# A change to a kernel

A Trainium2 kernel in raw Bass. Each change is traced through the code before it is run; then its result is given, and at the end why.

## The inputs

From the reference program:

~~~python
D_MODEL = 1024
BATCH = 1
SEQ = 512
DEPTH = 1
N_META = 16
EPS = 1e-6
ATT_HEADS = 8
ATT_HEAD_DIM = 64
ATT_WIDTH = ATT_HEADS * ATT_HEAD_DIM
Q_BLOCK = 128
HGRN_HEADS = 8
HGRN_K = 128
HGRN_V = 128
HGRN_KEY_WIDTH = HGRN_HEADS * HGRN_K
HGRN_WIDTH = HGRN_HEADS * HGRN_V
HGRN_CHUNK = 64
N_GROUPS = 4
EXPERTS_PER_GROUP = 8
N_EXPERTS = N_GROUPS * EXPERTS_PER_GROUP
TOP_K = 2
EXPERT_FF = 512
MOE_BLOCK = 128
IN_SIZES = (ATT_WIDTH, ATT_WIDTH, ATT_WIDTH, ATT_HEADS, HGRN_KEY_WIDTH, HGRN_KEY_WIDTH, HGRN_WIDTH, HGRN_WIDTH, D_MODEL, D_MODEL)
IN_WIDTH = sum(IN_SIZES)
D_FF = 2816
FOURIER_GROUPS = 8
FOURIER_GROUP_DIM = 64
D_FOURIER = FOURIER_GROUPS * FOURIER_GROUP_DIM
D_SCONV = 512
SCONV_WIDTH = 3
DN_HEADS = 4
DN_HEAD_DIM = 128
D_DN = DN_HEADS * DN_HEAD_DIM
DN_CONV_WIDTH = 3
CHUNK = 64
N_BRANCH = 3
PROJ_SIZES = (D_FOURIER, 3 * D_SCONV, 3 * D_DN, D_DN, 2 * DN_HEADS, 2 * DN_HEADS, N_BRANCH * D_MODEL)
_drawn_inputs = setup_inputs
def setup_inputs(seed=0):
    out = dict(first_inputs(seed))
    for name, value in second_inputs(seed + 1).items():
        if name != "x":
            out[name + "_2"] = value
    return out
def setup_inputs(seed=0):
    import zlib
    import numpy as np
    out = dict(_drawn_inputs(seed))
    spreads = {}
    factors = {'hgrn_norm_w': 3.416, 'b_router_group': 6.093, 'b_router_expert': 4.662, 'dn_norm_2': 3.91}
    for name, (base, spread) in spreads.items():
        noise = np.random.default_rng([zlib.crc32(name.encode()), seed]).standard_normal(out[name].shape)
        drawn = base * np.exp(spread * noise) if base else spread * noise
        out[name] = jnp.asarray(drawn.astype(out[name].dtype))
    for name, factor in factors.items():
        out[name] = (out[name] * factor).astype(out[name].dtype)
    return out
~~~

## The kernel

This version passes the check below. Parts that the changes do not touch are left out, as marked.

~~~python
from contextlib import ExitStack
import numpy as np
import concourse.bass as bass
from concourse import mybir
F32 = mybir.dt.float32
F32R = mybir.dt.float32r
I32 = mybir.dt.int32
U32 = mybir.dt.uint32
ALU = mybir.AluOpType
ACT = mybir.ActivationFunctionType
AX = mybir.AxisListType.X
MUL, ADD, SUB, MAX = ALU.mult, ALU.add, ALU.subtract, ALU.max
D, NM, S, L = 1024, 16, 512, 528
HF = 264
FF, NE, EFF = 2816, 32, 512
# ... lines 16 to 22 stand in the diff
SLOT = 2048
NSLOT = 4
BIG = 1e30
SETS = {"log": "natural_log_exp_and_others", "exp": "exp_and_others", "sigmoid": "sigmoid_and_others",
        "silu": "silu_and_others"}
HOLDS = {ACT.Ln: ("log",), ACT.Exp: ("log", "exp"), ACT.Tanh: ("exp", "sigmoid", "silu"), ACT.Sigmoid: ("sigmoid",),
# ... lines 29 to 34 left out
    at, n = {}, 0
    for name, w in widths.items():
        at[name] = n
        n += w
    return at, n
VEC, NVEC = offsets(VECW)
CON, NCON = offsets(CONW)
# ... lines 42 to 85 left out
        self.sem, self.base, self.n, self.engine = sem, base, 0, engine
    def next(self):
        self.n += 1
        return self.sem
# ... lines 90 to 92 left out
    def at(self, n):
        return self.sem, self.base + n
    def last(self):
        return self.sem, self.base + self.n
class Signals:
    def __init__(self, nc):
        self.nc, self.idle, self.open, self.count = nc, {}, [], 0
    def take(self, engine, name):
        idle = self.idle.setdefault(engine, [])
        if idle:
            sem, base = idle.pop(0)
        else:
            self.count += 1
            sem, base = self.nc.alloc_semaphore(f"{engine}_{name}{self.count}"), 0
# ... lines 107 to 109 left out
    def pe(self, name):
        return self.take("pe", name)
    def dve(self, name):
        return self.take("dve", name)
    def act(self, name):
        return self.take("act", name)
# ... lines 116 to 121 left out
    def close(self, kept=()):
        for s in self.open:
            if s not in kept:
                self.idle[s.engine].append((s.sem, s.base + s.n))
        self.open = list(kept)
class K:
    def __init__(self, nc, a, out):
        self.nc, self.a, self.out = nc, a, out
        self.P, self.V, self.A, self.G, self.SP = nc.tensor, nc.vector, nc.scalar, nc.gpsimd, nc.sync
        self.sig = Signals(nc)
        self.ps = nc.alloc_psum_tensor("ps", [128, 8, 512], F32).ap()
# ... lines 133 to 136 left out
        self.places, self.loads, self.idle_landed, self.sent_early = [], 0, [], []
        self.lend(*self.both("ring", [128, NSLOT, SLOT]))
        sb = self.sb
        con, vec = sb("con", [128, NCON]), sb("vec", [128, NVEC])
        self.con_all, self.vec_all = con, vec
        self.con = {n: con[:, CON[n]:CON[n] + w] for n, w in CONW.items()}
        self.vec = {n: vec[:, VEC[n]:VEC[n] + w] for n, w in VECW.items()}
# ... lines 144 to 147 left out
        self.sq, self.rb = sb("sq", [128, 2, L]), sb("rb", [128, L])
        self.fin, self.eps2 = sb("fing", [128, 2, 8]), sb("eps2", [128, 1])
        self.ones, self.eps, self.warm = sb("o1", [128, 128]), sb("eps", [128, 1]), sb("warm", [128, 1])
# ... lines 151 to 153 left out
    def both(self, name, shape, st=None):
        at = -(-self.nc.sbuf_base // 32) * 32
        x = st.enter_context(self.nc.sbuf_tensor(name, shape, F32)).ap() if st else self.sb(name, shape)
        return x, self.nc.alloc_sbuf_tensor_at(name + "r", shape, F32R, offset=at).ap()
    def at(self, name, shape, offset, dt=F32):
        return self.nc.alloc_sbuf_tensor_at(name, shape, dt, offset=offset).ap()
    def high(self, st, name):
        self.uh = st.enter_context(self.nc.sbuf_tensor(name, [128, 8, L], F32R)).ap()
    def mm(self, out, lhsT, rhs, start, stop):
        return self.P.matmul(out, lhsT, rhs, start=start, stop=stop, skip_group_check=True)
# ... lines 164 to 166 left out
    def table(self, func, prefer=None):
        if self.set not in HOLDS[func]:
            self.set = prefer or HOLDS[func][0]
            self.A.preload_act_table_set(SETS[self.set])
    def wide(self, b, p=128):
        return self.ps[0:p, b:b + 2, 0:HF]
    def take(self, *banks):
        for value in dict.fromkeys(v for b in banks for v in self.until[b]):
            self.P.wait_ge(*value)
        for b in banks:
            self.until[b] = ()
    def give(self, banks, *values):
        for b in banks:
            self.until[b] = values
    def busy(self, b, n):
        self.take(b)
        for _ in range(n):
            self.mm(self.ps[:, b, 0:128], self.ones, self.ones, True, True)
    def pair(self, n=3):
        b = 2 * (self.turn % n)
        self.turn += 1
        self.take(b, b + 1)
        return b
    def lend(self, more, rounded, *free, last=False):
        for i in range(more.shape[1]):
            self.slots.append((more[:, i, :], rounded[:, i, :]))
            sem, n = self.idle_landed.pop(0) if self.idle_landed else (
                self.nc.alloc_semaphore(f"weights{len(self.landed)}"), 0)
            self.landed.append(sem)
            self.landings.append(n)
            self.reuse.append(free)
            self.order.insert(len(self.order) if last else i, len(self.slots) - 1)
    def early(self, more, rounded, src, *free):
        for value in free:
            self.SP.wait_ge(*value)
        sem, n = self.idle_landed.pop(0) if self.idle_landed else (
            self.nc.alloc_semaphore(f"early{len(self.sent_early)}"), 0)
        self.SP.dma_start(more, src).then_inc(sem, 16)
        self.sent_early.append(((more, rounded), sem, n + 16))
    def adopt(self, *readers_done):
        place = self.sent_early.pop(0)
        self.places.append(place)
        self.loads += 1
        self.slots.append(place[0])
        self.landed.append(place[1])
# ... lines 212 to 217 stand in the diff
        self.idle_landed += [(self.landed[s], self.landings[s]) for s in range(first, first + n)]
    def load(self, src, n, *readers_done):
        s = self.order.pop(0)
        self.order.append(s)
        for value in self.reuse[s]:
            self.SP.wait_ge(*value)
        self.SP.dma_start(self.slots[s][0][:, 0:n], src).then_inc(self.landed[s], 16)
        self.reuse[s] = readers_done
        self.landings[s] += 16
        self.places.append((self.slots[s], self.landed[s], self.landings[s]))
        self.loads += 1
    def chunk(self, i):
        return self.places[i][0][0]
    def rounded(self, i):
# ... lines 232 to 242 left out
def after(eng, *values):
    for sem, n in values:
        eng.wait_ge(sem, n)
# ... lines 246 to 270 left out
    ins = []
# ... lines 272 to 299 left out
class Norm:
    def __init__(self, k, r0, gathered=False):
        self.k, self.r0, self.n = k, r0, L - r0
        self.gathered = k.sig.dve("gathered") if gathered else None
        sig = k.sig
        self.square, self.sumsq, self.log, self.root = sig.act("square"), sig.pe("sumsq"), sig.act("log"), sig.act("root")
        self.scaled = sig.dve("scaled")
        self.sigs = [self.square, self.sumsq, self.log, self.root, self.scaled] + ([self.gathered] if gathered else [])
# ... lines 308 to 334 left out
    def gathered_pe(self, before=0, behind=0):
        k = self.k
        k.take(6, 7)
        k.busy(6, before)
        k.P.wait_ge(*self.gathered.at(7))
        for j, (c0, c1) in enumerate(split(0, self.n)):
            ins = k.mm(k.ps[:, 6 + j, 0:c1 - c0], k.ones, k.rb[:, c0:c1], True, True)
        ins.then_inc(self.sumsq.next(), 1)
        k.give((6, 7), self.log.at(1))
        if behind:
            k.busy(2 * (k.turn % 3), behind)
    def root_act(self, *values, sums=None):
        k, n = self.k, self.n
        src = k.wide(6) if n > 512 else k.ps[:, 6, 0:n]
        rb = k.rb[:, 0:n]
        k.table(ACT.Ln)
        after(k.A, *values)
        k.A.wait_ge(*(sums or self.sumsq.at(1 if self.gathered else 8)))
        k.A.activation(two(rb) if n > 512 else rb, src, ACT.Ln, bias=k.eps[:, 0:1], scale=1.0 / D).then_inc(
            self.log.next(), 1)
        k.A.wait_ge(*self.log.at(1))
        k.A.activation(rb, rb, ACT.Exp, scale=-0.5).then_inc(self.root.next(), 1)
# ... lines 357 to 361 left out
        k.V.scalar_tensor_tensor(out=out[:, m, self.r0:L], in0=x[:, m, self.r0:L], scalar=w[m],
                                 in1=k.rb[:, 0:self.n], op0=MUL, op1=MUL).then_inc(self.scaled.next(), 1)
# ... lines 364 to 369 left out
class Entry:
# ... lines 371 to 373 left out
        sig = k.sig
        self.parts = Parts(k, "e")
        self.square, self.log, self.root = sig.act("square"), sig.act("log"), sig.act("root")
        self.gathered, self.sumsq = sig.dve("gathered"), sig.pe("sumsq")
        self.sigs = [self.parts.high, self.parts.low, self.square, self.gathered, self.sumsq, self.log, self.root]
# ... lines 379 to 385 left out
        k.V.scalar_tensor_tensor(out=self.lo[:, m, c], in0=k.hT[:, m, c], scalar=self.gains[m],
                                 in1=self.hi[:, m, c].bitcast(F32), op0=MUL, op1=SUB).then_inc(self.parts.low.next(), 1)
# ... lines 388 to 407 left out
    def root_act(self):
        k, n = self.k, self.n
        rb = k.rb[:, 0:n]
        k.table(ACT.Ln)
        k.A.wait_ge(*self.sumsq.at(1))
        k.A.activation(two(rb) if n > 512 else rb, k.wide(6) if n > 512 else k.ps[:, 7, 0:n], ACT.Ln, bias=k.eps[:, 0:1],
                       scale=1.0 / D).then_inc(self.log.next(), 1)
        k.A.wait_ge(*self.log.at(1))
        k.A.activation(rb, rb, ACT.Exp, scale=-0.5).then_inc(self.root.next(), 1)
class Split:
    def __init__(self, k, name):
        self.k, self.place, self.size, self.before = k, [], [], {}
        self.cast, self.rest, self.used = k.sig.act("cast" + name), k.sig.dve("rest" + name), k.sig.pe("used" + name)
        self.sigs = [self.cast, self.rest, self.used]
    def load(self, src):
        k, n = self.k, src.shape[-1]
        self.place.append(k.loads)
        self.size.append(n)
        k.load(src, n, self.used.at(len(self.place)))
        return len(self.place) - 1
    def part(self, i):
        return self.k.chunk(self.place[i])[:, 0:self.size[i]]
# ... lines 430 to 446 left out
        self.before[i] = j
# ... lines 448 to 463 left out
        V, h = self.k.V, h.bitcast(F32)
# ... lines 465 to 487 left out
    def act(self, W):
        k = self.k
        for m in range(8):
            self.n.square_act(k.hT, m, k.ld_h[m // 2].last())
        W.cast_act(0)
        W.cast_act(1)
        self.n.root_act()
        for m in range(8):
            self.n.high_act(self.parts, m)
    def pe(self):
        for m in range(8):
            self.n.sum_pe(m)
        self.k.busy(0, 12)
# ... lines 501 to 512 left out
        self.ahead = None
        self.k, self.norm, self.parts, self.oaT = k, norm, parts, oaT
# ... lines 515 to 518 left out
        self.prob, self.probT = sb("P", [128, 3, L]), sb("PT", [128, 3, 5, 128])
        self.sm = sb("sm", [128, 3, 4])
        sig = k.sig
        self.forget = sig.pe("forget")
        self.score, self.turned, self.value = sig.pe("score"), sig.pe("turned"), sig.pe("value")
# ... lines 524 to 529 left out
        self.sigs = [self.value, self.o_out, self.turn_dve]
        self.W = Split(k, "a")
        k.lend(*k.both("amore", [128, 3, SLOT], st))
        self.bank = {}
# ... lines 534 to 540 left out
        k, P = self.k, self.k.P
# ... lines 542 to 575 left out
        P = k.P
# ... lines 577 to 584 left out
        k, P = self.k, self.k.P
# ... lines 586 to 599 left out
        k, P = self.k, self.k.P
# ... lines 601 to 608 left out
        k, P = self.k, self.k.P
# ... lines 610 to 623 left out
        k, A = self.k, self.k.A
# ... lines 625 to 630 left out
        A.activation(f1, f1, ACT.Exp, scale=-1.0).then_inc(g.next(), 1)
        A.wait_ge(*g.last())
        A.activation(f1, f1, ACT.Ln, bias=1.0).then_inc(g.next(), 1)
# ... lines 634 to 657 left out
        k, A, i = self.k, self.k.A, p % 2
# ... lines 659 to 674 left out
        k, V = self.k, self.k.V
# ... lines 676 to 715 left out
        k, V, i = self.k, self.k.V, p % 2
# ... lines 717 to 729 left out
class Branch:
    def __init__(self, k, st, oaT):
        self.k, self.oaT = k, oaT
        self.gt = st.enter_context(k.nc.sbuf_tensor("gt", [128, 2, S], F32)).ap()
        sig = k.sig
        self.prod = sig.pe("bprod")
        self.sigm, self.mixed = sig.act("bsigm"), sig.dve("bmixed")
        self.part, self.chunk, self.bank = {}, {}, {}
    def load(self, W, m):
        k = self.k
        self.W = W
        self.part[m] = W.load(k.a["w_oa"][m, :, 0:1024])
        self.chunk[m] = k.loads
        k.load(k.a["w_oa"][m, :, 1024:1536], 512, self.prod.at(m + 1))
    def pe(self, m, pair):
        k, P = self.k, self.k.P
# ... lines 746 to 764 left out
    def act(self, m):
        k, A, i = self.k, self.k.A, self.part[m]
        self.W.ahead_act(i)
        for _ in range(7):
            yield 1
        k.table(ACT.Tanh)
        A.wait_ge(*self.W.used.at(i + 1))
        A.activation(self.gt[:, m % 2, :], k.ps[:, self.bank["gate", m], :], ACT.Tanh,
                     scale=0.5).then_inc(self.sigm.next(), 1)
        for _ in range(4):
            yield 1
    def dve(self, m):
        k, V = self.k, self.k.V
# ... lines 778 to 784 left out
        V.scalar_tensor_tensor(out=k.hT[:, m, NM:L], in0=self.gt[:, m % 2, :], scalar=1.0,
                               in1=k.ps[:, self.bank["prod", m], :], op0=ADD, op1=MUL).then_inc(self.mixed.next(), 1)
# ... lines 787 to 797 left out
        part[n, h] = W.load(k.a["w_hg"][h, :, 1024 * x:1024 * x + 1024])
class Hgrn:
    def __init__(self, k, st, oh, branch, W, part, ahead):
        self.k, self.oh, self.branch, self.ahead = k, oh, branch, ahead
# ... lines 802 to 810 left out
        sig = k.sig
# ... lines 812 to 816 left out
        self.d_exp, self.kdt_out, self.o_sq, self.root = (sig.act(n) for n in ("hdexp", "hkdt", "hosq", "hroot"))
# ... lines 818 to 822 left out
        self.gn, self.fin, self.o_log = sig.dve("hgn"), sig.dve("hfin"), sig.act("holog")
        self.sigs = [self.fin, branch.mixed, branch.sigm, self.root]
        self.W, self.part = W, part
        self.bank = {}
        self.np = self.nr = 0
    def pair(self):
        b = 2 * (self.np % 2)
        self.np += 1
        self.k.take(b, b + 1)
        return b
# ... lines 833 to 848 left out
    def pe(self):
        fill = Fill()
        for h in range(10):
            fill.rest += ([self.project_pe(h)] if h < 8 else []) + [self.branch.pe(m, self.pair) for m in BESIDE[h]]
            for n in range(8 if h else 0):
                if h < 9:
                    self.level_pe(h - 1, n)
                fill(STEPS[h][0])
                if h >= 2:
                    self.output_pe(h - 2, n)
                fill(STEPS[h][1])
            fill(1000)
# ... lines 861 to 863 left out
        self.bank[n, h] = b = self.pair()
# ... lines 865 to 891 left out
        k, P, i = self.k, self.k.P, h % 2
# ... lines 893 to 917 left out
        k, P, i, i3 = self.k, self.k.P, h % 2, h % 3
# ... lines 919 to 944 left out
        A, lbv = self.k.A, self.lbv
# ... lines 946 to 977 left out
        k, A, i, i3 = self.k, self.k.A, h % 2, h % 3
# ... lines 979 to 1001 left out
        k, A, i3, b = self.k, self.k.A, h % 3, self.bank["vturn", h]
# ... lines 1003 to 1006 left out
        A, i = self.k.A, h % 2
# ... lines 1008 to 1020 left out
        k, A, i = self.k, self.k.A, h % 2
# ... lines 1022 to 1025 left out
        k, A, i = self.k, self.k.A, h % 2
# ... lines 1027 to 1029 left out
    def root_act(self, h):
        k, A = self.k, self.k.A
        k.table(ACT.Ln)
        A.wait_ge(*self.sum.at(h + 1))
        if h:
            A.wait_ge(*self.fin.at(h))
        rb = k.rb[:, 0:S]
        A.activation(rb, k.ps[:, self.bank["sum", h], :], ACT.Ln, bias=k.eps[:, 0:1], scale=1.0 / 128).then_inc(
            self.o_log.next(), 1)
        A.wait_ge(*self.o_log.last())
        A.activation(rb, rb, ACT.Exp, scale=-0.5).then_inc(self.root.next(), 1)
    def dve(self):
        k, V = self.k, self.k.V
# ... lines 1043 to 1072 left out
        k, V, W, i = self.k, self.k.V, self.W, h % 2
# ... lines 1074 to 1098 left out
    def level_dve(self, h, n):
        k, V, i = self.k, self.k.V, h % 2
        bb, kd = self.bb[:, i, :], self.kd[:, i, :]
        hs = 64 >> n
        if n < 7:
            nb = S // (2 * hs)
            blocks = lambda x: x.rearrange("p (n x) -> p n x", n=nb)
# ... lines 1106 to 1145 left out
        src = k.ps[:, self.bank["level", h, n], 0:256].rearrange("p (c n x) -> p c n x", c=4, n=nb)
# ... lines 1147 to 1150 left out
    def output_dve(self, h, n):
        k, V, i, i3 = self.k, self.k.V, h % 2, h % 3
# ... lines 1153 to 1164 left out
        if n == 7:
            rb = k.rb[:, 0:S]
            V.wait_ge(*self.root.at(h + 1))
# ... lines 1168 to 1170 left out
            V.scalar_tensor_tensor(out=self.oh[:, h, :], in0=self.oo[:, i, :], scalar=self.hn, in1=rb, op0=MUL,
                                   op1=MUL).then_inc(self.fin.next(), 1)
MIXED = [(0, 0)] + [p for m in range(7) for p in ((0, m + 1), (1, m))] + [(1, 7)]
class MixOut:
    def __init__(self, k, st, oh, oh_at, gt, nrm, W):
        self.k, self.oh, self.oh_at, self.gt, self.nrm, self.W = k, oh, oh_at, gt, nrm, W
        sb = lambda n: st.enter_context(k.nc.sbuf_tensor(n, [128, 8, S], F32R)).ap()
        self.oH, self.oL = sb("moh"), sb("mol")
        self.po, self.pm = Parts(k, "mo"), Parts(k, "mm")
# ... lines 1180 to 1185 stand in the diff
    def product_pe(self, i, xh, xl, r0, first, free):
        k = self.k
        w = self.W.halves_pe(i)
# ... lines 1189 to 1191 left out
    def pe(self):
        k = self.k
        for i, (x, m) in enumerate(MIXED):
            if x:
                self.product_pe(i, self.oH, self.oL, 0, None if m else self.po.low, self.gated.at(m + 1))
            else:
                self.product_pe(i, k.uh, k.ul, NM, None, self.sigm.at(m + 1))
        for m in range(8):
# ... lines 1200 to 1211 stand in the diff
            k.P.wait_ge(*self.gained.at(m + h + 1))
            k.mm(k.ps[64 * h:64 * h + 36, b, :], k.wr[:, m + h, :], self.oh[:, m + h, :], m == 0, m == 6).then_inc(
                self.logits.next(), 1)
    def gain_act(self, m):
        k = self.k
        k.A.wait_ge(*self.h_out.at(m + 1))
        k.A.activation(self.oh[:, m, :], k.hT[:, m, NM:L], ACT.Copy, scale=k.vec["ffn"][:, m:m + 1]).then_inc(
            self.gained.next(), 1)
    def act(self):
# ... lines 1221 to 1224 left out
        for i, (x, m) in enumerate(MIXED):
# ... lines 1226 to 1232 left out
            A.activation(self.gt[:, m % 2, :], k.ps[:, self.bank[i], :], ACT.Tanh, scale=0.5).then_inc(
# ... lines 1234 to 1283 left out
def block1(k):
    loads = [k.ld_vec, k.ld_con, k.ld_wf, k.ld_wr]
    with ExitStack() as st:
# ... lines 1287 to 1305 left out
        oh = st.enter_context(k.nc.sbuf_tensor("oh", [128, 8, S], F32)).ap()
        with ExitStack() as st2:
            branch = Branch(k, st, oaT)
            W2 = Split(k, "m1")
            rec = Hgrn(k, st2, oh, branch, W, part, W2)
            k.spill1 = k.nc.dram_tensor("hspill1", [128, 8, L], F32, kind="Internal").ap()
            k.spilled = k.sig.pdma("spilled")
# ... lines 1313 to 1327 stand in the diff
            k.join_but_pe(*rec.sigs, k.spilled)
            k.turn = rec.np % 2
            k.sig.close(loads + W2.sigs)
        norm = Norm(k, NM, True)
        mix = MixOut(k, st, oh, oh_at, branch.gt, norm, W2)
        mix.pe()
        mix.act()
# ... lines 1335 to 1341 stand in the diff
        self.k, self.mix, self.norm, self.nxt = k, mix, mix.nrm, nxt
        sb = lambda name, shape, dt=F32: st.enter_context(k.nc.sbuf_tensor(name, shape, dt)).ap()
        self.lg, self.oh = sb("lg", [128, 4, 36]), sb("roh", [128, 2, 4, 32])
# ... lines 1345 to 1353 left out
        self.lgT, self.ac = sb("lgT", [36, S]), sb("eact", [128, 2, 512])
        self.lgT2 = k.sq[0:36, 0, 0:S]
        self.cmp = self.lgT[0:1, 0:32 * NOV].rearrange("p (n e) -> p n e", n=NOV)
        self.xT, self.hT = sb("exT", [128, 2, 8, 64]), sb("ehT", [128, 2, 4, 64])
        sb("rpad", [128, (mix.oh_at - k.nc.sbuf_base) // 4])
# ... lines 1359 to 1367 stand in the diff
        self.step, self.ranked, self.placed = sig.dve("step"), sig.dve("ranked"), sig.dve("placed")
        self.gated, self.indexed, self.blocks = (sig.dve(n) for n in ("gated", "indexed", "blocks"))
        self.spread, self.given = sig.dve("spread"), sig.dve("given")
        self.rows = [sig.pdma(f"rows{i}") for i in range(4)]
        self.cleared = sig.pool("cleared")
        self.bank = {}
# ... lines 1374 to 1385 stand in the diff
        ins.then_inc(self.lturn.next(), 1)
        k.give((b, b + 1), self.biased.at(1), self.rooted.at(1))
        for i in range(1, 4):
            self.row_pe(i)
        k.busy(6, 12)
        P.wait_ge(*self.both.at(1))
# ... lines 1392 to 1394 left out
        P.wait_ge(*self.summed.at(4))
        k.mm(k.ps[:, b, 32:128], k.ones, flat(self.pre[:, 0:3, :]), False, True)
# ... lines 1397 to 1403 stand in the diff
            for j in range(8):
                ins = k.mm(k.ps[64 * h:64 * h + 64, b, 0:NE // 2], self.R[:, j, :], self.B[:, j, h:NE:2], j == 0, j == 7)
        ins.then_inc(self.pick.next(), 1)
# ... lines 1407 to 1412 left out
        ins.then_inc(self.pick.next(), 1)
        k.give((b, b + 1), self.given.at(4))
    def row_pe(self, i):
# ... lines 1416 to 1420 left out
        ins.then_inc(self.rturn.next(), 1)
        k.give((b, b + 1), self.rowed.at(2 * i + 2))
    def row_act(self, i):
        A, ps, b = self.k.A, self.k.ps, self.bank["row", i]
        A.wait_ge(*self.rturn.at(i + 1))
        for j in range(2):
            A.activation(self.sent[:, i, 512 * j:512 * j + 512], ps[:, b + j, :], ACT.Copy, scale=self.rt[:, i:i + 1]).then_inc(
# ... lines 1428 to 1436 stand in the diff
        k.table(ACT.Exp)
        A.wait_ge(*self.gdiff.at(1))
        A.activation(gd, gd, ACT.Exp).then_inc(self.gexp.next(), 1)
# ... lines 1440 to 1443 left out
        A.activation(v2, v2, ACT.Exp).then_inc(self.vexp.next(), 1)
        self.row_act(3)
    def pool(self):
        k, G = self.k, self.k.G
        G.dma_start(k.hT[:, :, 0:NM], k.a["m2T"]).then_inc(k.ld_m2.landing(), 16)
        for i in range(4):
            G.wait_ge(*self.rowed.at(2 * i + 2))
            G.dma_start(k.vrow[128 * i:128 * i + 128, :], self.sent[:, i, :]).then_inc(self.rows[i].landing(), 16)
        G.wait_ge(*self.rturn.at(4))
        G.memset(self.xg, 0.0).then_inc(self.cleared.next(), 1)
    def first_dve(self, out, eq, w):
# ... lines 1455 to 1460 left out
        V.tensor_tensor(out, eq, m.unsqueeze(2).to_broadcast(list(eq.shape)), ALU.is_equal).then_inc(s.next(), 1)
    def dve(self):
        k, V, mix, iota = self.k, self.k.V, self.mix, self.k.con["io"]
# ... lines 1464 to 1482 stand in the diff
        up = lambda x, n: x.unsqueeze(2).to_broadcast([128, 4, n])
        row = lambda x, n: x[:, 0:n].unsqueeze(1).to_broadcast([128, 4, n])
        g1, gx, gd = (self.g4[:, j, :].rearrange("p (a c) -> p a c", a=4) for j in range(3))
        V.wait_ge(*self.biased.at(1))
# ... lines 1487 to 1497 left out
        for i in range(4):
            V.tensor_tensor(ee[:, i, :].rearrange("p (g e) -> p g e", g=4),
                            lg[:, i, 4:36].rearrange("p (g e) -> p g e", g=4),
                            gx[:, i, :].unsqueeze(2).to_broadcast([128, 4, 8]), ADD).then_inc(s.next(), 1)
# ... lines 1502 to 1523 left out
        V.tensor_tensor(e2, oh[:, 0], oh[:, 1], ADD).then_inc(self.both.next(), 1)
        V.wait_ge(*self.both.at(1))
# ... lines 1526 to 1537 left out
    def place_dve(self):
# ... lines 1539 to 1558 left out
        V.tensor_tensor_scan(end, k.ones[:, 0:32], nob, 0.0, MUL, ADD).then_inc(s.next(), 1)
        V.tensor_tensor(past, f(6).unsqueeze(2).to_broadcast([128, 8, 7]),
                        edge.unsqueeze(1).to_broadcast([128, 8, 7]), ALU.is_ge).then_inc(s.next(), 1)
# ... lines 1562 to 1565 left out
        V.tensor_tensor(prod.rearrange("p k a e -> p (k a) e"), oh.rearrange("p k a e -> p (k a) e"),
                        nob.unsqueeze(1).to_broadcast([128, 8, 32]), MUL).then_inc(s.next(), 1)
# ... lines 1568 to 1581 left out
        V.tensor_tensor(here.rearrange("p k a n -> p (k a) n"), iota[:, 0:NBLK].unsqueeze(1).to_broadcast([128, 8, NBLK]),
                        f(10).unsqueeze(2).to_broadcast([128, 8, NBLK]), ALU.is_equal).then_inc(s.next(), 1)
# ... lines 1584 to 1587 left out
        V.tensor_tensor(four(self.G), here, self.gate.unsqueeze(3).to_broadcast([128, 2, 4, NBLK]), MUL).then_inc(
            self.spread.next(), 1)
        b = self.bank["pick"]
        V.wait_ge(*self.pick.at(1))
        V.tensor_scalar(self.idx, k.ps[:, b, 0:NE // 2], -1.0, float(S), MUL, ADD).then_inc(self.indexed.next(), 1)
        V.tensor_scalar(self.pair, k.ps[:, b, 0:NE // 2], -1.0, float(S), MUL, ADD).then_inc(self.given.next(), 1)
        V.wait_ge(*self.pick.at(2))
        over = k.ps[0:64, b + 1, NBLK:NBLK + NOV]
        V.tensor_scalar(self.more, over, -1.0, float(S), MUL, ADD).then_inc(self.given.next(), 1)
# ... lines 1597 to 1599 left out
        V.tensor_tensor(self.cmp, end[0:1].unsqueeze(1).to_broadcast([1, NOV, 32]),
                        iota[0:1, 0:NOV].unsqueeze(2).to_broadcast([1, NOV, 32]), ALU.is_le).then_inc(s.next(), 1)
# ... lines 1602 to 1604 left out
        V.tensor_scalar(self.ov[:, 1:1 + NOV], self.ovf, NE - 1.0, None, ALU.min).then_inc(self.blocks.next(), 1)
        V.tensor_copy(self.ov[:, 0:1], end[0:1, 31:32]).then_inc(self.blocks.next(), 1)
class Experts:
    def __init__(self, k, st, route, more, free, nxt, ahead):
# ... lines 1609 to 1623 stand in the diff
        self.xturn, self.hturn, self.into, self.outof = sig.pe("xturn"), sig.pe("hturn"), sig.pe("into"), sig.pe("outof")
        self.comb = sig.pe("ecomb")
        self.x_out, self.silu, self.y_act, self.high = sig.act("exout"), sig.act("silu"), sig.act("ey"), sig.act("eyhigh")
        self.prod, self.h_out, self.y_dve, self.low = sig.dve("eprod"), sig.dve("ehout"), sig.dve("ey"), sig.dve("eylow")
        self.ones, self.added, self.split = sig.dve("eones"), sig.dve("eadded"), sig.dve("esplit")
        self.sigs = [self.added, self.outof, self.silu]
    def chunk_in(self, e):
        return self.chunk0 + (6 * e - 2 if e else 0)
    def chunk_out(self, e):
        return self.chunk0 + (6 * e + 8 if e < NE - 1 else 6 * e + 4)
# ... lines 1634 to 1643 left out
    def steps(self, e):
        return range(4 * (e - 3), 4 * (e - 3) + 4) if e >= 3 else ()
    def sp(self):
# ... lines 1647 to 1664 stand in the diff
                self.product_pe("in", e, self.xT[:, e % 2], self.chunk_in(e), 4, self.x_out.at(e + 1), self.into,
                                self.prod.at(e + 1))
                if e == 0:
# ... lines 1668 to 1676 left out
    def to_pe(self, n):
        k, b, (q, m) = self.k, self.bank("to", n), divmod(n, 8)
        k.take(b)
        if m == 0:
            k.P.wait_ge(*self.low.at(q + 2 if q == NE // 2 - 1 else q + 1))
            k.P.wait_ge(*self.ones.at(q + 1))
        c = slice(128 * m, 128 * m + 128)
        k.mm(k.ps[:, b, :], self.yh[q % 2][:, c], self.to[:, q % 2, :], True, False)
        k.mm(k.ps[:, b, :], self.yl[q % 2][:, c], self.to[:, q % 2, :], False, True).then_inc(self.comb.next(), 1)
# ... lines 1686 to 1792 left out
    def first_rest_dve(self):
        k, V = self.k, self.k.V
        y, yh, yl = (x[1][0:64] for x in (self.yb, self.yh, self.yl))
# ... lines 1796 to 1800 left out
    def second_rest_dve(self):
        k, V = self.k, self.k.V
        y, yh, yl = (x[1][64:128] for x in (self.yb, self.yh, self.yl))
# ... lines 1804 to 1831 left out
class Overflow:
    def __init__(self, k, st, route):
# ... lines 1834 to 1839 left out
        sem = lambda n: Sig(k.nc.alloc_semaphore("over_" + n), 0, n)
# ... lines 1841 to 1866 left out
    def sp(self, e):
        k, SP = self.k, self.k.SP
# ... lines 1869 to 1911 left out
    def act(self):
        k, A = self.k, self.k.A
        A.wait_ge(*self.into.at(4))
        A.activation(self.hb[:, 0, :], k.ps[0:64, 1, :], ACT.Silu).then_inc(self.silu.next(), 1)
# ... lines 1916 to 1938 left out
class BlockEnd:
# ... lines 1940 to 1954 left out
    def constants_dve(self):
        k, V, g, fin = self.k, self.k.V, self.k.vec["fin"], self.k.fin
# ... lines 1957 to 1981 left out
    def act(self, added, W):
        k, A = self.k, self.k.A
        A.wait_ge(*self.small.at(6))
        A.copy(k.uh[:, :, 0:NM], self.um).then_inc(self.mhigh.next(), 1)
        for m in range(8):
            A.wait_ge(*added.at(4 * NE - 7 + m))
            A.activation(k.uh[:, m, NM:L], k.hT[:, m, NM:L], ACT.Copy, scale=k.fin[:, 1, m:m + 1]).then_inc(
                self.parts.high.next(), 1)
            if m == 3:
                k.table(ACT.Ln)
                W.cast_act(3)
            if m >= 3:
                self.square_act(m - 3)
        for m in range(5, 8):
            self.square_act(m)
# ... lines 1997 to 2037 left out
    def pe(self, exp):
        self.exp = exp
        self.k.busy(0, 8)
        for m in range(4):
            exp.to_pe(4 * NE - 8 + m)
# ... lines 2043 to 2053 left out
    def root_act(self):
        k, rb = self.k, self.k.rb[:, NM:L]
        k.table(ACT.Ln)
        k.A.wait_ge(*self.sumsq.at(1))
        k.A.activation(rb, k.ps[:, 6, :], ACT.Ln, bias=k.eps2[:, 0:1], scale=1.0 / D).then_inc(self.log.next(), 1)
        k.A.wait_ge(*self.log.at(1))
        k.A.activation(rb, rb, ACT.Exp, scale=-0.5).then_inc(self.root.next(), 1)
# ... lines 2061 to 2083 left out
def experts(k, mix, free, kept):
    W = Split(k, "f1")
    end = BlockEnd(k)
    with ExitStack() as st:
        route = Route(k, st, mix, end)
# ... lines 2089 to 2118 left out
class Ffn:
# ... lines 2120 to 2141 left out
    def place(self, g, j):
# ... lines 2143 to 2161 left out
    def give(self, b, value):
        self.k.give((b, b + 1) if self.r0 == 0 else (b,), value)
# ... lines 2164 to 2271 left out
    def dve(self):
        k, r0, V, W, y, nxt = self.k, self.r0, self.k.V, self.W, self.k.uT, self.nxt
        rb = self.row(k.rb[:, 0:L - r0])
        for g in range(3):
# ... lines 2276 to 2293 left out
            for m in range(8):
# ... lines 2295 to 2301 left out
                dst, src = self.row(y[:, m, r0:L]), self.acc(self.bank[i])
# ... lines 2303 to 2332 left out
class Tail:
# ... lines 2334 to 2394 left out
    def root_act(self, x):
        k, rb = self.k, self.k.rb[:, self.half(x)]
        k.A.wait_ge(*self.sumsq.at(x + 1))
        k.A.activation(rb, k.ps[:, 6 + x, 0:256], ACT.Ln, bias=k.eps[:, 0:1], scale=1.0 / D).then_inc(self.log.next(), 1)
        k.A.wait_ge(*self.log.at(x + 1))
        k.A.activation(rb, rb, ACT.Exp, scale=-0.5).then_inc(self.root.next(), 1)
    def act(self):
        self.k.table(ACT.Ln)
        for x in range(2):
            for m in range(4, 8):
                self.square_act(x, m)
            self.root_act(x)
# ... lines 2407 to 2458 left out
    def sp(self):
        k, SP = self.k, self.k.SP
# ... lines 2461 to 2494 left out
class Decays:
# ... lines 2496 to 2515 left out
    def logits_pe(self):
        k, P = self.k, self.k.P
        self.bank["logit"] = b = 6
        k.take(6)
        P.wait_ge(*self.row_out.at(1))
        for n in range(NC2):
            ins = k.tr(k.ps[0:C2, b, 16 * n:16 * n + 16], self.bl[:, C2 * n:C2 * n + C2])
        ins.then_inc(self.logit.next(), 1)
        k.give((b,), self.biased.at(1))
    def src(self):
# ... lines 2526 to 2583 left out
class ConvFourier:
# ... lines 2585 to 2608 left out
    def load(k, W):
        for j in range(4):
            for x in (3, 0, 1, 2):
                W.load(k.a["w_sf"][j, :, 1024 * x:1024 * x + 1024])
            if j == 0:
                W.load(k.a["w_ba"])
# ... lines 2615 to 2783 left out
class Gates:
    def __init__(self, k, st, sc, fo):
        self.k, self.sc, self.fo = k, sc, fo
        self.gt = st.enter_context(k.nc.sbuf_tensor("mgt", [128, 2, S], F32)).ap()
# ... lines 2788 to 2792 left out
    def load(self, W, m):
        k, w = self.k, self.k.a["w_out2"][m]
        self.W = W
        self.part["f", m] = W.load(w[:, 0:1024])
        self.part["s", m] = W.load(w[:, 1024:2048])
        self.chunk[m] = k.loads
        k.load(w[:, 3072:4096], 1024, self.prod.at(2 * m + 2))
        self.part["d", m] = W.load(w[:, 2048:3072])
# ... lines 2801 to 2822 left out
    def pe(self, m, pair):
        k, c = self.k, self.chunk[m]
        yield from self.gate_pe("f", m, pair, self.sigm.at(3 * m + 1))
        yield from self.gate_pe("s", m, pair, self.sigm.at(3 * m + 2))
        w = k.chunk(c)
        k.P.wait_ge(*k.there(c))
        yield from self.out_pe("F", m, tiles(kt(w[:, 0:512], 4), 4), self.fo, 0, pair, self.f_out.at(m + 1))
        yield from self.out_pe("S", m, tiles(kt(w[:, 512:1024], 4), 4), self.sc, NM, pair, self.s_mul.at(m + 1))
        yield from self.gate_pe("d", m, pair, self.sigm.at(3 * m + 3))
# ... lines 2832 to 2892 left out
class DeltaNet:
# ... lines 2894 to 2934 left out
    def load(self, n, h):
        x = "qkvz".index(n)
        self.weights[n, h] = self.W.load(self.k.a["w_dn"][h, :, 1024 * x:1024 * x + 1024])
# ... lines 2938 to 2951 left out
    def pair(self):
        self.nb += self.nb % 2
        b = self.nb % 4
        self.nb += 2
        self.k.take(b, b + 1)
        return b
# ... lines 2958 to 2969 left out
    def part(self, b, n, p=128):
        return self.k.ps[0:p, b + n // 3, C2 * (n % 3):C2 * (n % 3) + C2]
    def at(self, x, d, n):
        return x[:, d, C2 * n:C2 * n + C2]
# ... lines 2974 to 3214 left out
    def root_act(self, h, x):
        k, A = self.k, self.k.A
        k.table(ACT.Ln)
        A.wait_ge(*self.norms.at(2 * h + x + 1))
        if x or h:
            A.wait_ge(*(self.unit.at(2 * h + 1) if x else self.dn_out.at(h - 1) if h > 1 else self.unit.at(2)))
        A.activation(two(k.rb), k.wide(self.bank["norm", h, x]), ACT.Ln, bias=k.eps[:, 0:1]).then_inc(self.log.next(), 1)
        A.wait_ge(*self.log.last())
        A.activation(k.rb, k.rb, ACT.Exp, scale=-0.5).then_inc(self.root.next(), 1)
# ... lines 3224 to 3456 left out
    def step_dve(self, h, step, d, fill):
# ... lines 3458 to 3468 left out
        S = self.Sd[:, d, :]
# ... lines 3470 to 3638 left out
def mixer(k, norm, nxt, kept):
    with ExitStack() as st:
# ... lines 3641 to 3666 left out
        free = [s.last() for s in net.sigs + [gates.sent, k.spilled]]
# ... lines 3668 to 3682 left out
def layout(i):
# ... lines 3684 to 3689 left out
    vec = np.zeros((128, NVEC), np.float32)
# ... lines 3691 to 3749 left out
def program(nc, a, out):
# ... lines 3751 to 3753 left out
    mix, free = block1(k)
    with ExitStack() as k.st:
        norm, W, free = experts(k, mix, free, kept)
# ... lines 3757 to 3762 left out
        last, free = mixer(k, mixed, second, kept)
# ... lines 3764 to 3778 left out
~~~

## The check

Each version is built for the chip and then run in the instruction-level simulator with its race detector on. The run must end, and the outputs must be finite and agree with the reference within bounds. A version can fail by a data race, a semaphore race, a deadlock, NaN or inf, wrong values, a read of memory that it has not written, or a refusal by the build. The simulator fills memory that was never written with NaN and refuses most reads of bytes that still belong to an earlier tile. The race detector takes semaphore waits and drains, with what follows from them, as order. Queue order serves between TensorE's matmuls and transposes, except in the row-tile case below; on another engine it does not order a compute instruction's write after an earlier compute instruction's read, whatever the distance. It also counts as data races, when nothing orders them, two engines on one PSUM bank and 32-partition quadrant, reads included; two matmuls from different row tiles of one tiling mode into one bank and quadrant; and two Pool instructions in which different Q7 cores both read or both write the same 16 partitions, the cores being counted from each operand's start partition. A wait on an engine's compute instruction covers its earlier compute instructions. Most reads of SBUF or PSUM bytes last written under another tensor's name are refused, padding included.

## Change 1, to the kernel above

~~~diff
--- before.py
+++ after.py
@@ -16,7 +16,7 @@
 CAP = 64
 NOV = 16
 NBLK = NE + NOV
-EARLY = 5
+EARLY = 8
 C2, NC2 = 88, 6
 LF, FOLD = L // 2 + 1, ((0, 88), (88, 176), (176, 265))
 EPS = 1e-6
@@ -212,6 +212,14 @@
         self.landings.append(place[2])
         self.reuse.append(readers_done)
         self.order.append(len(self.slots) - 1)
+    def once(self, place, src, at, *free):
+        for value in free:
+            self.SP.wait_ge(*value)
+        sem, n = self.idle_landed.pop(0) if self.idle_landed else (
+            self.nc.alloc_semaphore(f"once{self.loads}"), 0)
+        self.SP.dma_start(place[0], src).then_inc(sem, 16)
+        self.places.insert(at, (place, sem, n + 16))
+        self.loads += 1
     def take_back(self, n):
         first = len(self.slots) - n
         self.order = [s for s in self.order if s < first]
@@ -1180,6 +1188,7 @@
         sig = k.sig
         self.sigm, self.gated, self.mixed, self.h_out = sig.act("msigm"), sig.dve("mgated"), sig.dve("mmixed"), sig.dve("mh")
         self.gained, self.logits, self.lg_out = sig.act("gained"), sig.pe("logits"), sig.dve("lgT")
+        self.lg_out2, self.rooted = sig.act("lgT2"), sig.act("rooted")
         self.back = sig.pdma("hback")
         self.sigs = [self.h_out, self.nrm.square, self.W.used]
         self.bank = {}
@@ -1200,12 +1209,14 @@
             self.product_pe(16 + m, k.uh, k.ul, NM, None if m else self.pm.low, self.h_out.at(m + 1))
         k.P.wait_ge(*k.ld_wr.last())
         self.lg_bank = b = k.pair()
-        for m in range(0, 4, 2):
+        for m in range(0, 8, 2):
             self.logits_pe(m)
-        self.nrm.gathered_pe()
-        for m in range(4, 8, 2):
-            self.logits_pe(m)
-        k.give((b, b + 1), self.lg_out.at(2))
+        k.give((b, b + 1), self.lg_out.at(1), self.lg_out2.at(1))
+        self.turn_bank = b = k.pair()
+        k.P.wait_ge(*self.nrm.gathered.at(7))
+        for i in range(4):
+            ins = k.mm(k.ps[:, b + 1, i:i + 1], k.rb[:, 128 * i:128 * i + 128], k.ones[:, 0:1], True, True)
+        ins.then_inc(self.nrm.sumsq.next(), 1)
     def logits_pe(self, m):
         k, b = self.k, self.lg_bank
         for h in range(2):
@@ -1313,15 +1324,18 @@
             k.G.dma_start(k.spill1, k.hT).then_inc(k.spilled.landing(), 16)
             rec.pool()
             rec.sp()
-            ahead, rounded = k.at("eahead", [128, EARLY, SLOT], 182464), k.at("eaheadr", [128, EARLY, SLOT], 182464, F32R)
+            ahead, rounded = k.at("eahead", [128, EARLY, SLOT], 157888), k.at("eaheadr", [128, EARLY, SLOT], 157888, F32R)
             for x, m in MIXED:
                 W2.load(k.a["w_oh"][m, :, 1024 * x:1024 * x + 1024])
                 i = m - 3
-                if x and 0 <= i < EARLY:
-                    k.early(ahead[:, i, :], rounded[:, i, :], k.a["w_ein"][i // 4, i % 4], rec.fin.at(8))
+                if x and i >= 0:
+                    k.early(ahead[:, (i + 3) % EARLY, :], rounded[:, (i + 3) % EARLY, :], k.a["w_ein"][i // 4, i % 4], rec.fin.at(8))
             for m in range(4):
                 for x in range(2):
                     W2.load(k.a["w_o"][m, :, 1024 * x:1024 * x + 1024])
+                if m == 1:
+                    for i in range(5, EARLY):
+                        k.early(ahead[:, (i + 3) % EARLY, :], rounded[:, (i + 3) % EARLY, :], k.a["w_ein"][i // 4, i % 4], W2.used.at(16))
             rec.pe()
             rec.act()
             rec.dve()
@@ -1335,7 +1349,7 @@
         mix.dve()
         mix.pool()
         k.join(*mix.sigs)
-        k.sig.close(loads + norm.sigs + [mix.gained, mix.logits, mix.lg_out])
+        k.sig.close(loads + norm.sigs + [mix.gained, mix.logits, mix.lg_out, mix.lg_out2, mix.rooted])
     return mix, [s.last() for s in mix.sigs]
 class Route:
     def __init__(self, k, st, mix, nxt):
@@ -1359,9 +1373,9 @@
         self.raw, self.xg = mix.oh, sb("xg", [128, 2, D])
         self.sent = k.uT.rearrange("p a c -> p (a c)")[:, 0:4 * D].rearrange("p (i d) -> p i d", i=4)
         sig = k.sig
-        self.lturn, self.rturn, self.tturn = sig.pe("lturn"), sig.pe("rturn"), sig.pe("rootturn")
+        self.lturn, self.rturn = sig.pe("lturn"), sig.pe("rturn")
         self.rank, self.pick = sig.pe("rank"), sig.pe("pick")
-        self.lg_out, self.rooted = mix.lg_out, sig.act("rooted")
+        self.lg_out, self.lg_out2, self.rooted = mix.lg_out, mix.lg_out2, mix.rooted
         self.gexp, self.vexp, self.rowed = (sig.act(n) for n in ("gexp", "vexp", "row"))
         self.biased, self.gdiff, self.vdiff, self.both = (sig.dve(n) for n in ("biased", "gdiff", "vdiff", "both"))
         self.summed = sig.dve("rsummed")
@@ -1374,12 +1388,9 @@
     def pe(self):
         k, P = self.k, self.k.P
         self.row_pe(0)
-        self.bank["lturn"] = b = k.pair()
-        P.wait_ge(*self.norm.root.at(1))
-        for i in range(4):
-            ins = k.mm(k.ps[:, b + 1, i:i + 1], k.rb[0:1, 128 * i:128 * i + 128], k.ones[0:1, 0:1], True, True)
-        ins.then_inc(self.tturn.next(), 1)
-        P.wait_ge(*self.lg_out.at(2))
+        self.bank["lturn"] = b = self.mix.turn_bank
+        P.wait_ge(*self.lg_out.at(1))
+        P.wait_ge(*self.lg_out2.at(1))
         for i in range(4):
             for h, lgT in enumerate((self.lgT, self.lgT2)):
                 ins = k.mm(k.ps[:, b, 36 * i:36 * i + 36], lgT[:, 128 * i:128 * i + 128], k.ident[0:36, 0:36], h == 0, h == 1)
@@ -1397,7 +1408,7 @@
         ins = k.mm(k.ps[:, b + 1, 0:32], k.ones, self.pre[:, 3, :], True, True)
         ins.then_inc(self.rank.next(), 1)
         k.give((b, b + 1), self.ranked.at(1))
-        k.busy(6, 24)
+        k.busy(6, 8)
         P.wait_ge(*self.placed.at(1))
         self.bank["pick"] = b = k.pair()
         for h in range(2):
@@ -1428,9 +1439,16 @@
                 self.rowed.next(), 1)
     def act(self):
         k, A = self.k, self.k.A
-        self.norm.root_act()
-        A.wait_ge(*self.tturn.at(1))
-        A.copy(self.rt, k.ps[:, self.bank["lturn"] + 1, 0:4]).then_inc(self.rooted.next(), 1)
+        norm, mix = self.norm, self.mix
+        A.wait_ge(*mix.logits.at(8))
+        A.wait_ge(*norm.gathered.at(6))
+        A.copy(self.lgT2, k.ps[64:100, mix.lg_bank, :]).then_inc(self.lg_out2.next(), 1)
+        k.table(ACT.Ln)
+        A.wait_ge(*norm.sumsq.at(1))
+        A.activation(self.rt, k.ps[:, mix.turn_bank + 1, 0:4], ACT.Ln, bias=k.eps[:, 0:1], scale=1.0 / D).then_inc(
+            norm.log.next(), 1)
+        A.wait_ge(*norm.log.at(1))
+        A.activation(self.rt, self.rt, ACT.Exp, scale=-0.5).then_inc(self.rooted.next(), 1)
         A.wait_ge(*self.rooted.at(1))
         self.row_act(0)
         gd = self.g4[:, 2, :]
@@ -1464,19 +1482,19 @@
         for j in range(8):
             V.tensor_scalar(self.row[:, 64 * j:64 * j + 64], iota, 64.0 * j, None, ADD)
         V.tensor_scalar(self.io, iota, -1.0, 64.0, MUL, ADD).then_inc(self.step.next(), 1)
-        V.wait_ge(*self.norm.root.at(1))
-        for h, lgT in enumerate((self.lgT, self.lgT2)):
-            V.wait_ge(*mix.logits.at(7 + h))
-            p = slice(64 * h, 64 * h + 36)
-            V.tensor_tensor(lgT, k.ps[p, mix.lg_bank, :], k.rb[p, 0:S], MUL).then_inc(self.lg_out.next(), 1)
+        V.wait_ge(*mix.logits.at(7))
+        V.tensor_copy(self.lgT, k.ps[0:36, mix.lg_bank, :]).then_inc(self.lg_out.next(), 1)
         self.choose_dve()
         self.place_dve()
     def choose_dve(self):
         k, V, s = self.k, self.k.V, self.step
         lg, oh, ee, e2, down, iota = self.lg, self.oh, self.ee, self.e2, self.io, k.con["io"]
         V.wait_ge(*self.lturn.at(1))
-        V.tensor_tensor(lg, k.ps[:, self.bank["lturn"], 0:144].rearrange("p (a c) -> p a c", a=4),
-                        k.vec["rb"].unsqueeze(1).to_broadcast([128, 4, 36]), ADD).then_inc(self.biased.next(), 1)
+        V.wait_ge(*self.rooted.at(1))
+        for i in range(4):
+            ins = V.scalar_tensor_tensor(out=lg[:, i, :], in0=k.ps[:, self.bank["lturn"], 36 * i:36 * i + 36],
+                                         scalar=self.rt[:, i:i + 1], in1=k.vec["rb"], op0=MUL, op1=ADD)
+        ins.then_inc(self.biased.next(), 1)
         gl = lg[:, :, 0:4]
         gm, gsum, pg = (self.s[:, j, 0:4] for j in range(3))
         v1, v2 = self.s[:, 4, 0:4], self.s[:, 5, 0:4]
@@ -1609,15 +1627,18 @@
         self.nxt, self.ahead = nxt, ahead
         self.k, self.route, self.xg, self.idx = k, route, route.xg, route.idx
         sb = lambda name, shape, dt=F32: st.enter_context(k.nc.sbuf_tensor(name, shape, dt)).ap()
-        self.more = more
+        self.more = more + 1
         both = k.both("rmore", [128, more, SLOT], st)
-        k.lend(*(x[:, 0:1, :] for x in both), route.rturn.at(4))
+        used = k.at("rused", [128, 1, SLOT], 100032), k.at("rusedr", [128, 1, SLOT], 100032, F32R)
+        k.lend(*(x[:, 0:1, :] for x in both), *(r.at(16) for r in route.rows))
         k.lend(*(x[:, 1:more - EARLY, :] for x in both), *free)
+        k.lend(*used, route.blocks.at(2), route.pick.at(2), last=True)
         self.xT, self.hT, self.ac = route.xT, route.hT, route.ac
         self.to = sb("eto", [128, 2, S], F32R)
         y, r = (x.rearrange("p a c -> p (a c)") for x in (k.uT, k.ul))
         part = lambda x, j: x[:, 1024 * j:1024 * j + 1024]
-        self.yb, self.yl, self.yh = [part(y, j) for j in (0, 1)], [part(r, j) for j in (0, 1)], [part(r, j) for j in (2, 3)]
+        self.yb, self.yl, self.yh = [part(y, j) for j in (0, 2)], [part(r, j) for j in (0, 2)], [part(r, j) for j in (1, 3)]
+        self.spare = [(y[:, SLOT * j:SLOT * j + SLOT], r[:, SLOT * j:SLOT * j + SLOT]) for j in range(2)]
         self.chunk0 = k.loads
         sig = k.sig
         self.got = [sig.pdma(f"got{i}") for i in range(2)]
@@ -1647,18 +1668,19 @@
         k = self.k
         for i in range(EARLY):
             k.adopt(self.into.at(i + 1))
-        for e in range(NE + 1):
+        rows = [r.at(16) for r in self.route.rows]
+        k.load(k.a["w_eout"][0, 0], 2048, self.outof.at(1))
+        k.load(k.a["w_ein"][2, 0], 2048, self.into.at(9))
+        k.once(self.spare[0], k.a["w_eout"][0, 1], self.chunk_out(0) + 1, *rows)
+        k.once(self.spare[1], k.a["w_ein"][2, 1], self.chunk_in(2) + 1)
+        for e in range(2, NE + 1):
             if e < NE:
-                for c in range(4):
-                    if 4 * e + c < EARLY:
-                        continue
+                for c in range(2 if e == 2 else 0, 4):
                     k.load(k.a["w_ein"][e, c], 2048, self.into.at(4 * e + c + 1))
-            if e:
-                for c in range(2):
-                    k.load(k.a["w_eout"][e - 1, c], 2048, self.outof.at(2 * (e - 1) + c + 1))
+            for c in range(2):
+                k.load(k.a["w_eout"][e - 1, c], 2048, self.outof.at(2 * (e - 1) + c + 1))
         k.take_back(self.more)
     def pe(self):
-        self.k.busy(6, 11)
         self.rows_pe(0)
         for e in range(NE + 1):
             if e < NE:
~~~

### Trace

1. The diff, hunk by hunk.
- `EARLY` goes 5→8.
- `once` sends one DMA to a place outside the slot list and inserts it into `places`.
- `MixOut` gains ACT signals `lg_out2` and `rooted`. All eight logit steps run in a row, and `gathered_pe` gives way to four one-column matmuls into `turn_bank + 1`.
- `eahead` moves to 157888 with 8 slots. Places are `(i + 3) % EARLY`, and loads 5..7 wait for `W2.used.at(16)`.
- The block1 close keeps the two new signals.
- `Route`: `tturn` is gone, `lturn` uses `turn_bank`, and a `busy` shrinks. ACT copies `lgT2` and makes `rt`. DVE copies raw `lgT` and scales later.
- `Experts`: a slot `rused` at 100032, slot 0 freed by `rows`, `yb`/`yl`/`yh` re-parted, two `spare` places, new `sp` order, one `busy` removed.

2. Early region. 157888 + 8·8192 = 223424, and before it was 182464 + 5·8192 = 223424, so the end is unchanged. Place for i=0 is (0+3)%8 = 3, at 157888 + 24576 = 182464, as before. i=4 gives 7, the last. i=5,6,7 give 0,1,2, bytes 157888..182464. Are those bytes live in `MixOut`? Its printed allocations are only `moh` and `mol`, 16384 bytes each. Both are read by the `x=1` entries of `MIXED`, which has 1+14+1 = 16 entries. The later products `16 + m` read `k.uh, k.ul`. `used.at(16)` is a PE signal of the 16th weight part, so it covers all reads of `oH`/`oL`, and the PE waited on their writers through `po.low`. The Hgrn tensors below them lie behind the join that those writers passed.

3. Can that new SP wait hang? When SP reaches it, 16 + 4 loads have been issued (m=0,1 of `w_o`). Product 15 needs parts 0..15. A cast running a few parts ahead stays below part 20. Load 20 is needed only after `used.at(16)`. No cycle. `sent_early` order is 0..4 from m=3..7, then 5,6,7. `adopt` pops 0..7 with readers `into.at(1..8)`.

4. `places` indices, relative to `chunk0`. Adopted: 0..7 = in(0), in(1). The load of out(0,0) is 8, and in(2,0) is appended as 9. `once` inserts out(0,1) at `chunk_out(0)+1` = 9, pushing in(2,0) to 10 = `chunk_in(2)`. The second `once` inserts at 11. Then e=2 loads c=2,3 at 12,13, and out(1) at 14,15 = 6·1+8. Middle trip e=3: in at 16..19, out(2) at 20,21. Last: in(31) at 184..187, out(30) 188,189, out(31) at 190 = 6·31+4. All agree.

5. Slot count for `take_back(self.more)`: 1 + (more−8−1) + 1 + 8 = more+1, equal to `self.more = more + 1`. `once` adds no slot. Its semaphore is popped from `idle_landed` for good with target n+16, so no second stream increments it.

6. Slot 0 of `rmore` overlays part of `mix.oh`. The old free value was `rturn.at(4)`. Each `rows[i]` DMA follows `rowed.at(2i+2)`, which follows `rturn.at(i+1)`, so `rows` at 16 implies it. Can SP waiting on `rows` hang? Rows depend on PE turns, ACT and Pool, and no printed expert load feeds those.

7. Spares. `spare[0]` is columns 0..2047 of `uT`/`ul`, `spare[1]` 2048..4095 of 8·528 = 4224, in bounds. `sent` occupies the same 4096 columns, last read by the `rows` DMAs, and SP waits on all four before the first `once`; the second follows on SP. That `ul` is the rounded alias of `uT` is in left-out lines, as is the product body.

8. Who overwrites the spares? `yb[0]`, `yh[0]` (parts 0,1) lie in `spare[0]`, which holds w_eout[0,1]. If the out product finished one column half per chunk, its y could be written while chunk 1 is read. Sizes: 512 × 1024 in two chunks of 2048 means two 128-row k tiles of 1024 columns, or four tiles of 512 columns. The printed "in" call passes 4 chunks with one `prod.at(e+1)` release, which suits accumulation over all chunks before output. So y(0) follows `outof.at(2)`, as far as the print shows. `spare[1]` holds w_ein[2,1], read by `into.at(10)`. Parts 2,3 first receive the y of expert 2, after its in product. Within a pair, `yh` is still apart from `yb`/`yl`.

9. `rused`, 100032..108224, lies under Route tensors whose offsets are left out. Its wait is `blocks.at(2)`, the last printed DVE op of the route, and `pick.at(2)`, the last PE pick. It is last among lent slots, so early DMAs do not meet it. Whether a tensor needed later lies there cannot be read, and no fault follows from the print.

10. Banks. `lg_bank` = X, `turn_bank` = X+2, row 0 = X+4, row 1 = X again after `lg_out.at(1), lg_out2.at(1)`. Row 2 takes X+2 after `biased`, `rooted`. Before `row_pe(2)` the PE has issued `lturn`; DVE `biased` needs `lturn` and `rooted`, and `rooted` needs only `sumsq`. No cycle. DVE reads partitions 0..35 of X and ACT 64..99: quadrants 0,1 against 2,3. The Trainium skill's PSUM page says different quadrants of one bank run clean. The PE's logit 8 writes quadrants 2,3 while DVE may read 0,1: also clean. ACT reads X+3 while the PE writes X+2: different banks.

11. The column matmuls: each `True, True` clears bits of its bank, not data (the PSUM page of the Trainium skill), so columns 0..3 all survive. Operands `rb` and `ones` are both F32. Result [p, i] is the square sum of token 128i+p, matching `lturn` block i. Ln, wait on `log.at(1)`, Exp gives the root in `rt`, and `table(ACT.Ln)` picks the set holding both.

12. `lgT2` is `k.sq[0:36, 0]`. ACT waits `gathered.at(6)`, yet there are seven gathers. Does the seventh read slot 0? With 8 squares and 7 sums, sum m takes square m; square 6 is in slot 0, square 7 in slot 1 if the slots alternate (body left out). Sum 6 therefore frees slot 0. The PE waits `lg_out2.at(1)` before reading.

13. DVE: four `scalar_tensor_tensor`, one PSUM tensor, one SBUF tensor and a pointer scalar, one increment on the last. It covers the earlier three. The wait on `rooted.at(1)` precedes them. Values: raw·root + bias equals the old normalised sum. `norm.root` now never counts, and its two printed route waiters are removed; `tturn` waiters are removed also. Kept sets include `norm.sigs`, `lg_out2`, `rooted`, so none is recycled early.

14. Removing `gathered_pe` drops the take and give of banks 6,7. `busy(6, 12)` still takes 6 with the earlier holders' values, and those absolute counts stay valid. The `busy` removed from Experts carried only its own take.

15. Weighing: no printed line yields a race, hang or wrong index. The riskiest access is the weight DMA into the spares, closed by the `rows` waits before it and by output only after both `outof` chunks. Next is `rused`, resting on `blocks.at(2)` with its offset unverified. Forecast: the version passes.

Verdict before the run: it passes the check (chance of passing: 73 in 100).

### Result

The version passed the check. It also gave the right result on a Trainium2 chip.

## Why change 1 passed

A near version failed with a semaphore race:

~~~text
SemaphoreRace: PE (I-7473) waits for semaphore $200 once94 >= 16, which can be met by SP (I-6975) (incremented it to 16) and also by SP (I-6976) (incremented it to 32): on hardware the wait may pass after either.
~~~

From that version to this one:

~~~diff
--- before.py
+++ after.py
@@ -221,5 +221,4 @@
         self.places.insert(at, (place, sem, n + 16))
         self.loads += 1
-        self.idle_landed.append((sem, n + 16))
     def take_back(self, n):
         first = len(self.slots) - n
~~~

The easiest place to break is the pair of one-off loads into `self.spare`. The two `once` calls follow each other on SP, and nothing between them waits for the first DMA to land. `once` takes a semaphore with `self.idle_landed.pop(0) if self.idle_landed else` a new one, and records the target `n + 16`. It never puts the pair back, so the second call cannot draw the first call's semaphore.

The near version ended `once` with `self.idle_landed.append((sem, n + 16))`. Its message names `once94`, a name only the allocating branch gives, so the idle list was empty at the first call. The appended entry was then popped by the second call with n = 16. SP I-6975 raises the semaphore to 16 and I-6976 to 32, and the PE waits for 16. The two are likely the spare loads, since the message gives no destinations.

The deciding rule is in the message: a wait must not be meetable by either of two increments, unless the one it did not count is ordered after the wait or after the increments that it counted; neither order holds between the two DMAs here. The Trainium skill's DMA page gives the hardware reason: two DMAs in flight on one semaphore can fill each other's count, so each in-flight buffer needs its own. In the passing version the list is still empty at both calls, so both allocate and each target is 16. The near version on a chip: not run.

The trace in hindsight. The forecast was right. Step 5 decided it: no second stream increments a `once` semaphore, the very property the near version lost. Its words "popped from `idle_landed` for good" are false here: the name `once94` shows an empty list, so the semaphore is newly allocated, n is 0 and the target is 16. The indices 8 to 11, 184 to 190 and the slot sum more+1 recount correctly.

Steps 8, 9 and 12 rested on left-out lines: the chunk shape of the out product, the tensors under 100032, and the slot used by each square. The simulator pass settles that none of these raced or gave wrong values there, and the chip run gave the right result.

To carry over. When a helper sends a DMA on a semaphore from a free list, check when that semaphore goes back: returned before its landing has been waited for, it can be drawn by the next DMA, and the first wait can then be met by either, unless that DMA is ordered after the wait or after the first landing.
